# A change to a kernel

A Trainium2 kernel in raw Bass. Each change is traced through the code before it is run; then its result is given, and at the end why.

## The inputs

From the reference program:

~~~python
D_MODEL = 2048
BATCH = 1
SEQ = 512
DEPTH = 1
CHUNK = 64
W_A = D_MODEL // 2
W_B = D_MODEL // 2
D_MIX = W_A + W_B
H_A = 8
D_K = W_A // H_A
D_V = W_A // H_A
CONV_WIDTH = 31
N_IN = 4 * W_A + 3 * W_B
EPS = 1e-6
LB_FLOOR = 1e-30
kernel_name = "hgrn2_conformer_hybrid_trunk"
_drawn_inputs = setup_inputs
def setup_inputs(seed: int = 0) -> dict:
    key = jax.random.key(seed)
    ks = jax.random.split(key, 12)
    f32 = jnp.float32
    x = jax.random.normal(ks[0], (BATCH, SEQ, D_MODEL), f32)
    pre_norm_g = 1.0 + 0.05 * jax.random.normal(ks[1], (DEPTH, D_MODEL), f32)
    post_norm_g = 1.0 + 0.05 * jax.random.normal(ks[2], (DEPTH, D_MODEL), f32)
    w_in = jax.random.normal(ks[3], (DEPTH, D_MODEL, N_IN), f32) * D_MODEL ** -0.5
    lb_logits = 0.5 * jax.random.normal(ks[4], (DEPTH, W_A), f32)
    hg_norm_g = 1.0 + 0.05 * jax.random.normal(ks[5], (DEPTH, D_V), f32)
    dw_kernel = jax.random.normal(ks[6], (DEPTH, CONV_WIDTH, W_B), f32) * CONV_WIDTH ** -0.5
    dw_bias = 0.02 * jax.random.normal(ks[7], (DEPTH, W_B), f32)
    conv_ln_g = 1.0 + 0.05 * jax.random.normal(ks[8], (DEPTH, W_B), f32)
    conv_ln_b = 0.02 * jax.random.normal(ks[9], (DEPTH, W_B), f32)
    w_out = jax.random.normal(ks[10], (DEPTH, D_MIX, D_MODEL), f32) * D_MIX ** -0.5
    return {"x": x, "pre_norm_g": pre_norm_g, "post_norm_g": post_norm_g, "w_in": w_in,
            "lb_logits": lb_logits, "hg_norm_g": hg_norm_g, "dw_kernel": dw_kernel,
            "dw_bias": dw_bias, "conv_ln_g": conv_ln_g, "conv_ln_b": conv_ln_b, "w_out": w_out}
def setup_inputs(seed=0):
    import zlib
    import numpy as np
    out = dict(_drawn_inputs(seed))
    spreads = {}
    factors = {'dw_bias': 3.836, 'conv_ln_g': 2.777, 'conv_ln_b': 7.651}
    for name, (base, spread) in spreads.items():
        noise = np.random.default_rng([zlib.crc32(name.encode()), seed]).standard_normal(out[name].shape)
        drawn = base * np.exp(spread * noise) if base else spread * noise
        out[name] = __import__('jax').numpy.asarray(drawn.astype(out[name].dtype))
    for name, factor in factors.items():
        out[name] = (out[name] * factor).astype(out[name].dtype)
    return out
~~~

## The kernel

This version passes the check below. Parts that the changes do not touch are left out, as marked.

~~~python
from contextlib import ExitStack
import concourse.bass as bass
from concourse import mybir
def build_layer(nc, x, pre_norm_g, post_norm_g, w_in, lb_logits, hg_norm_g, dw_kernel, dw_bias,
                conv_ln_g, conv_ln_b, w_out, out):
    fp32, fp32r, i8 = mybir.dt.float32, mybir.dt.float32r, mybir.dt.int8
    ALU, ACT, AX = mybir.AluOpType, mybir.ActivationFunctionType, mybir.AxisListType
    ds = bass.ds
    P = 128
    _, T, D = x.shape
    W_A = lb_logits.shape[1]
    W_B = dw_bias.shape[1]
    TAPS = dw_kernel.shape[1]
    H = W_A // P
    J = W_B // P
    KT = D // P
    HK = KT // 2
    TT = T // P
    UW = HK * P
    RING = 4
# ... lines 21 to 24 left out
    AHEAD = 2
    CONV_T, HEAD_T = 3, 4
    CONV_U, HEAD_U = 2 * CONV_T, 2 * HEAD_T
    N_HEAD = J * CONV_U
    N_OUT = N_HEAD + H * HEAD_U
    CHUNKS = D // 512
    OUT_U = (W_A + W_B) // (2 * P)
    N_END = N_OUT + CHUNKS * OUT_U
# ... lines 33 to 36 left out
    LEVELS = [64, 32, 16, 8, 4, 2]
    NL = len(LEVELS)
    COPIES = NL + 1
    WHOLE = 2
    HALF = T // 2
    PAIRS = [0, 1, 2] + [H // 2 + q for q in range(J // 2)] + [3]
    MIX_AT = [2 * q + r for q in PAIRS for r in range(2)]
    ctx = ExitStack()
    with ctx:
        def sb(name, shape, dt=fp32):
            return ctx.enter_context(nc.sbuf_tensor(name, shape, dt))
        def sems(names):
            return [ctx.enter_context(nc.semaphore(n)) for n in names.split()]
        h_hi = sb("h_hi", [P, KT * T], fp32r)
        h_lo = sb("h_lo", [P, KT * T], fp32r)
        w_raw = sb("w_raw", [P, RING * UW])
        w_hi = sb("w_hi", [P, RING * UW], fp32r)
        w_lo = sb("w_lo", [P, RING * UW], fp32r)
        mix = sb("mix", [P, KT * T])
        gates = sb("gates", [P, J * T])
        work = sb("work", [P, 21 * T])
        def part(n, k=1):
            return work[:, n * T:(n + k) * T]
        t1, t2, t3, t4 = (part(n) for n in range(4))
        bcum, key, qry, kmod = (part(n) for n in range(4, 8))
# ... lines 62 to 67 stand in the diff
        grow = work[0:KT, 0:P]
        gcol = work[:, T:T + KT]
# ... lines 70 to 76 stand in the diff
        HGC = NPAR * J
        tap = sb("tap", [P, 2 * (TAPS + 1)])
        lnp = sb("lnp", [P, 2])
        lbw = sb("lbw", [P, 4 * H])
        lbp = sb("lbp", [P, 3 * H])
        hcur = sb("hcur", [P, 3])
        ebl = sb("ebl", [P, TT])
        ssq = sb("ssq", [P, TT * CHUNKS])
# ... lines 85 to 90 stand in the diff
        def x_banks(tt):
            return bank(0, 4) if tt == 1 else bank(4, 4)
        def x_half(tt, half):
            return mix[:, tt * D + half * UW:tt * D + (half + 1) * UW].rearrange("p (k t) -> p k t", t=P)
        def h_half(h, tt, half):
            return h[:, :].rearrange("p (k t) -> p k t", t=T)[:, half * HK:(half + 1) * HK, tt * P:(tt + 1) * P]
        LV0, LV1, XB, OB = bank(4), bank(5), bank(6), bank(7)
        (x_in0, x_in1, x_in2, x_in3, gain_in, par_in, res_in, stored) = sems(
            "x_in0 x_in1 x_in2 x_in3 gain_in par_in res_in stored")
        x_in = [x_in0, x_in1, x_in2, x_in3]
        raw_in = sems("raw_in0 raw_in1 raw_in2 raw_in3")
        (hi_done, lo_done, unit_done) = sems("hi_done lo_done unit_done")
        (pool_c, ident_ready, masks_ready, par_t, par_ready, lb_v, lb_s) = sems(
            "pool_c ident_ready masks_ready par_t par_ready lb_v lb_s")
        (gain_t, gain_col, eps_ready, x_ss, x_rst, x_scaled, x_tr, x_norm, x_hi, x_lo) = sems(
            "gain_t gain_col eps_ready x_ss x_rst x_scaled x_tr x_norm x_hi x_lo")
        (ug_s, ug_taken, glu_ready, u_taken, gb_taken, tap_ready, tap_done, ysum_done) = sems(
            "ug_s ug_taken glu_ready u_taken gb_taken tap_ready tap_done ysum_done")
        (mean_done, cen_done, csq_done, vacc_done, var_done, lnr_s) = sems(
            "mean_done cen_done csq_done vacc_done var_done lnr_s")
        (ln_x, ln_v, ln_s, ln_sig) = sems("ln_x ln_v ln_s ln_sig")
        (gate_taken, gate_s, gate_ls, gate_sig, gate_ready) = sems(
            "gate_taken gate_s gate_ls gate_sig gate_ready")
        (hc_ready, f_s, f_v, f_la, key_ready, q_taken, v_taken) = sems(
            "hc_ready f_s f_v f_la key_ready q_taken v_taken")
        (pair_d, pair_e, lev_d, lev_e, lev_ready, kdec_e, kdec_ready, qdec_e, qdec_ready, ebl_ready) = sems(
# ... lines 117 to 124 stand in the diff
        def cut(t, m, odd):
            return t.rearrange("p (g two m) -> p g two m", two=2, m=m)[:, :, odd, :]
        def pair_exp(first):
# ... lines 128 to 133 stand in the diff
        def run_pairs(m):
            return [(2 * m * r, m * r) for r in range(P // (2 * m))]
        def held(eng, value):
            return value if isinstance(value, int) else eng.to_reg(value)
        @block.sync
        def _(sp):
            def load_unit(n, slot, src, width):
                sp.dma_start(w_raw[:, slot * UW:(slot + 1) * UW].rearrange("p (k c) -> p k c", c=width),
                             src.rearrange("(k p) c -> p k c", p=P)).then_inc(raw_in[slot], 16)
            def in_unit(n, slot, half, col):
                load_unit(n, slot, w_in[0, half * UW:(half + 1) * UW, ds(col, P)], P)
            def conv_loads(i, first=False):
                for r in range(2):
                    for s in range(CONV_U):
# ... lines 148 to 152 left out
                        if first and m == RING:
                            par_loads()
                        if not (first and m < RING):
                            cut_before = held(sp, n - RING + 1)
                            sp.wait_ge(raw_in[m % RING], 16)
                            sp.wait_ge(lo_done, cut_before)
                        in_unit(n, m % RING, s % 2, CONV_COLS[s // 2] + (2 * i + r) * P)
# ... lines 160 to 175 left out
            with sp.Fori(0, H) as h:
                for u in range(HEAD_U):
                    n = N_HEAD + HEAD_U * h + u
                    cut_before = held(sp, n - RING + 1)
                    sp.wait_ge(raw_in[u % RING], 16)
                    sp.wait_ge(lo_done, cut_before)
                    in_unit(n, u % RING, u % 2, HEAD_COLS[u // 2] + h * P)
            with sp.Fori(0, CHUNKS) as c:
                for s in range(OUT_U):
                    n = N_OUT + OUT_U * c + s
                    cut_before = held(sp, n - RING + 1)
                    sp.wait_ge(raw_in[s % RING], 16)
                    sp.wait_ge(lo_done, cut_before)
                    load_unit(n, s % RING, w_out[0, 2 * P * PAIRS[s]:2 * P * (PAIRS[s] + 1), ds(c * 512, 512)], 512)
            parts = 0
            for tt in range(TT):
# ... lines 192 to 197 left out
        def _(pool):
# ... lines 199 to 204 left out
            link(g.memset(ones[:], 1.0))
            link(g.memset(ident[:], 1.0))
            g.affine_select(out=ident[:], in_=ident[:], pattern=[[-1, P]], compare_op=ALU.is_equal,
                            fill=0.0, base=0, channel_multiplier=1).then_inc(ident_ready, 1)
            link(g.memset(mask[:], 1))
            def lo_unit(n, s):
                pool.wait_ge(hi_done, n + 1)
                a = slice(s * UW, (s + 1) * UW)
                g.tensor_tensor(w_lo[:, a], w_raw[:, a], w_hi[:, a].bitcast(fp32), ALU.subtract).then_inc(lo_done, 1)
# ... lines 214 to 225 stand in the diff
                                           channel_multiplier=1)
                return g.affine_select(out=w, in_=w, pattern=then, compare_op=ALU.is_ge, fill=0.0, base=base,
                                       channel_multiplier=-1)
            PEEL = 3
            for n in range(PEEL * RING):
                lo_unit(n, n % RING)
                if 4 <= n < 4 + NL - WHOLE + 1:
                    link(mask_step(n - 4, False))
                    link(mask_step(n - 4, True))
            g.memset(probs, 0.0).then_inc(masks_ready, 1)
            with pool.Fori(PEEL, N_END // RING) as i:
                for s in range(RING):
                    lo_unit(RING * i + s, s)
# ... lines 239 to 246 stand in the diff
                A(w_hi[:, a], w_raw[:, a], ACT.Copy).then_inc(hi_done, 1)
            def softplus_of_abs(src, tmp, sem, base):
                A(tmp, src, ACT.Abs).then_inc(sem, 1)
                act.wait_ge(sem, base + 1)
                A(tmp, tmp, ACT.Exp, scale=-1.0).then_inc(sem, 1)
                act.wait_ge(sem, base + 2)
# ... lines 253 to 262 left out
            def x_hi_part(tt, half):
                act.wait_ge(x_norm, 2 * tt + half + 1)
                A(h_half(h_hi, tt, half), x_half(tt, half), ACT.Copy).then_inc(x_hi, 1)
# ... lines 266 to 268 left out
            hi_unit(0, 0, 0, first=True)
            x_hi_part(0, 0)
            hi_unit(1, 1, 0, first=True)
# ... lines 272 to 275 left out
            hi_unit(2, 2, 0, first=True)
            x_stats(3)
            hi_unit(3, 3, 0, first=True)
# ... lines 279 to 282 left out
            A(lbw[:, 0:H], lbw[:, 0:H], ACT.Exp).then_inc(lb_s, 1)
            act.wait_ge(lb_v, 5)
            A(lbp[:, 0:H], lbw[:, H:2 * H], ACT.Ln, scale=-1.0, bias=1.0).then_inc(lb_s, 1)
            A(lbw[:, 3 * H:4 * H], lbw[:, 2 * H:3 * H], ACT.Ln).then_inc(lb_s, 1)
            def take_gb(j):
                act.wait_ge(unit_done, CONV_U * (j + 1))
                A(gates[:, ds(j * T, T)], bank(gb_bank[0]), ACT.Copy).then_inc(gb_taken, 1)
            def conv_channel(j, r, q0, first, start):
                for s in range(CONV_U):
                    m = CONV_U * r + s + AHEAD
                    if not (start and m < RING):
                        hi_unit(CONV_U * j + s + AHEAD, m % RING, q0 + m // RING)
# ... lines 295 to 311 left out
            def ln_square(j):
# ... lines 313 to 315 left out
                A((t1, t2)[j % 2], mix[:, (H + j) * T:(H + j + 1) * T], ACT.Square).then_inc(csq_done, 1)
# ... lines 317 to 321 left out
            def ln_tile(j, s):
                if s == 0:
                    act.wait_ge(ln_v, 7 * j + 2)
                    A(t3, t1, ACT.Abs).then_inc(ln_s, 1)
                    A(t4, gates[:, ds(j * T, T)], ACT.Abs).then_inc(ln_s, 1)
# ... lines 327 to 333 left out
            def own(h, u, first):
                base = N_HEAD + HEAD_U * h
                if u == 2:
                    act.wait_ge(unit_done, base + 2)
                    if not first:
                        act.wait_ge(head_done, h - 1) if not isinstance(h, int) or h > 1 else None
# ... lines 340 to 351 left out
                if u == 4:
                    act.wait_ge(unit_done, base + 4)
                    if not first:
                        act.wait_ge(lev_done, 4 * h - 3)
                    A(qry, bank(1), ACT.Copy, scale=Q_SCALE).then_inc(q_taken, 1)
# ... lines 357 to 359 left out
                if u == 5:
# ... lines 361 to 364 left out
                    A(cut(kmod, 1, 1), cut(kmod, 1, 1), ACT.Exp).then_inc(lev_e, 1)
                    A(cut(kmod, 1, 0), cut(key, 1, 0), ACT.Copy).then_inc(lev_e, 1)
                    if not first:
                        act.wait_ge(st_done, h)
                        act.wait_ge(st_v, 3 * h)
                    for c in range(TT - 1):
                        A(kdec[:, c * P:(c + 1) * P], bcum[:, c * P:(c + 1) * P], ACT.Exp, scale=-1.0,
                          bias=bcum[:, (c + 1) * P - 1:(c + 1) * P]).then_inc(kdec_e, 1)
                    A(ebl[:, 0:TT - 1], bcum.rearrange("p (c t) -> p c t", t=P)[:, 0:TT - 1, P - 1], ACT.Exp).then_inc(ebl_ready, 1)
                if u == 6:
                    if not first:
                        act.wait_ge(o_done, h)
                    A(qdec[:, P:T], bcum[:, P:T], ACT.Exp).then_inc(qdec_e, 1)
                    act.wait_ge(unit_done, base + 6)
                    A(vals, bank(0), ACT.Copy).then_inc(v_taken, 1)
                    act.wait_ge(pair_d, h + 1)
                    A(pair_exp(first), pair_exp(first), ACT.Exp).then_inc(pair_e, 1)
            def late(g, u, first):
                if u == 0:
                    act.wait_ge(unit_done, N_HEAD + HEAD_U * (g + 1))
                    if not first:
                        act.wait_ge(head_done, g)
                    A(sgate, bank(1), ACT.Copy).then_inc(gate_taken, 1)
                    act.wait_ge(gate_taken, g + 1)
                    softplus_of_abs(sgate, t4, gate_s, 3 * g)
                if u == 1:
                    act.wait_ge(vt_done, g + 1)
                    A(vals, XB, ACT.Copy).then_inc(vt_taken, 1)
                    act.wait_ge(gate_ls, g + 1)
                    A(t4, t4, ACT.Exp).then_inc(gate_sig, 1)
                if u == 2:
                    act.wait_ge(kt_done, g + 1)
                    A(kdec[:, 0:T - P], XB[:, 0:T - P], ACT.Copy).then_inc(kt_taken, 1)
                if u == 6:
                    act.wait_ge(o_done, g + 1)
# ... lines 400 to 413 stand in the diff
                    gb_bank[0] = 1
                    take_gb(J - 1)
                own(0, u, True)
                if u >= 6:
                    for j in range(J // 2 * (u - 6), J // 2 * (u - 5)):
# ... lines 419 to 425 stand in the diff
                    own(h, u, False)
                    if u in (4, 5):
                        ln_tile(h - 1, u - 4)
            head_rest(1, True)
            with act.Fori(2, H) as h:
                head_rest(h, False)
            def mix_hi(at):
                m = MIX_AT[at]
                act.wait_ge(unit_done, N_OUT - 1 if at < HK else N_OUT)
                if m < H:
                    act.wait_ge(head_done, m + 1)
                else:
# ... lines 438 to 451 stand in the diff
                out_hi(0, s)
                late(H - 1, s, False)
                if s in (2, 3):
                    ln_tile(J - 1, s - 2)
                for at in {0: (6, 7), 1: (8, 9), 2: (10, 11), 3: (12,), 5: (13, 14), 7: (15,)}.get(s, ()):
                    mix_hi(at)
                if s == 5:
                    act.dma_start(gates[:, 0:D], post_norm_g[0].partition_broadcast(P)).then_inc(gain_in, 16)
            for c in range(1, CHUNKS):
                for s in range(OUT_U):
                    out_hi(c, s)
                    if c == 1 and s == 0:
                        act.wait_ge(mlo_done, KT)
                        for tt in range(TT):
# ... lines 466 to 469 left out
            for tt in range(TT):
                take_sq(CHUNKS - 1, tt)
                act.wait_ge(y_ssum, tt + 1)
                A(rst[:, tt:tt + 1], rst[:, TT + tt:TT + tt + 1], ACT.Ln, scale=1.0 / D, bias=EPSB).then_inc(y_rs, 1)
# ... lines 474 to 476 left out
        def _(dve):
# ... lines 478 to 481 left out
            def x_scale(tt):
                dve.wait_ge(x_rst, tt + 1)
                for half in range(2):
                    a = mix[:, tt * D + half * UW:tt * D + (half + 1) * UW]
                    V.tensor_scalar(a, a, rst[:, tt:tt + 1], None, ALU.mult).then_inc(x_scaled, 1)
            def x_gain(tt, half):
                dve.wait_ge(x_tr, 2 * tt + half + 1)
                g = gcol[:, half * HK:(half + 1) * HK].rearrange("p (k one) -> p k one", one=1)
                V.tensor_tensor(x_half(tt, half),
                                x_banks(tt)[:, half * UW:(half + 1) * UW].rearrange("p (k t) -> p k t", t=P),
                                g.broadcast_to([P, HK, P]), ALU.mult).then_inc(x_norm, 1)
            def x_lo_part(tt, half):
# ... lines 494 to 499 stand in the diff
            x_scale(0)
            x_gain(0, 0)
            x_scale(1)
            x_gain(0, 1)
            x_gain(1, 0)
# ... lines 505 to 519 left out
            V.tensor_tensor(lbw[:, 0:H], lgt, lgt, ALU.subtract).then_inc(lb_v, 1)
            dve.wait_ge(lb_s, 1)
            V.reciprocal(lbw[:, H:2 * H], lbw[:, 0:H]).then_inc(lb_v, 1)
            dve.wait_ge(lb_v, 2)
            V.tensor_tensor(lbw[:, 0:H], lbw[:, 0:H], lbw[:, H:2 * H], ALU.mult).then_inc(lb_v, 1)
            dve.wait_ge(lb_v, 3)
            V.tensor_tensor(lbw[:, H:2 * H], lbw[:, 0:H], lbw[:, 0:H], ALU.subtract).then_inc(lb_v, 1)
            dve.wait_ge(lb_v, 4)
            V.tensor_scalar(lbw[:, 2 * H:3 * H], lbw[:, H:2 * H], LB_FLOOR, 2.0 ** 50, ALU.max, ALU.mult).then_inc(lb_v, 1)
            dve.wait_ge(lb_s, 3)
            V.tensor_scalar(lbp[:, H:2 * H], lbw[:, 3 * H:4 * H], LN2_50, None, ALU.subtract).then_inc(lb_v, 1)
            dve.wait_ge(lb_v, 6)
            V.tensor_tensor(lbp[:, 2 * H:3 * H], lbp[:, 0:H], lbp[:, H:2 * H], ALU.subtract).then_inc(lb_v, 1)
            def conv_taps(j, r, a, b):
                acc = bank(2 + r)
                tp = tap[:, r * (TAPS + 1):(r + 1) * (TAPS + 1)]
                for w in range(a, b):
                    src = apad[r][:, w:w + T]
                    if w == 0:
                        V.tensor_scalar(acc, src, tp[:, 0:1], tp[:, TAPS:TAPS + 1], ALU.mult, ALU.add).then_inc(tap_done, 1)
                    else:
                        dve.wait_ge(tap_done, TAPS * j + w)
                        dst = acc if w < TAPS - 1 else mix[:, ds((H + j) * T, T)]
                        V.scalar_tensor_tensor(dst, src, tp[:, w:w + 1], acc, ALU.mult, ALU.add).then_inc(tap_done, 1)
            def add_to_sum(j, first):
                dve.wait_ge(tap_done, TAPS * (j + 1))
                y = mix[:, ds((H + j) * T, T)]
# ... lines 547 to 556 left out
            def conv_channel(j, r, first, second):
                for s in range(CONV_U):
                    if s == 2:
                        dve.wait_ge(ug_s, 3 * (j + 1))
                        V.scalar_tensor_tensor(glu, bank((3 * r) % 2), 0.0, glu, ALU.min, ALU.subtract).then_inc(ug_taken, 1)
# ... lines 562 to 578 left out
            def centre():
                dve.wait_ge(mean_done, 1)
                for j in range(J):
                    y = mix[:, (H + j) * T:(H + j + 1) * T]
# ... lines 583 to 592 left out
            def ln_tile(j, s, first):
                y = mix[:, ds((H + j) * T, T)]
# ... lines 595 to 603 left out
                if s == 1:
                    dve.wait_ge(ln_s, 4 * (j + 1))
                    V.scalar_tensor_tensor(t3, t1, 0.0, t3, ALU.min, ALU.subtract).then_inc(ln_v, 1)
                    V.scalar_tensor_tensor(t4, gb, 0.0, t4, ALU.min, ALU.subtract).then_inc(ln_v, 1)
                    dve.wait_ge(ln_v, 7 * j + 4)
                    V.tensor_tensor(t3, t3, t4, ALU.add).then_inc(ln_v, 1)
# ... lines 610 to 614 left out
            def own(h, u, first):
                base = N_HEAD + HEAD_U * h
                if u == 2:
                    if not first:
                        dve.wait_ge(f_la, 3 * h)
                    V.tensor_copy(hcur[:, :], lbp[:, :].rearrange("p (n j) -> p n j", j=H)[:, :, h]).then_inc(hc_ready, 1)
                    dve.wait_ge(f_s, 3 * (h + 1))
                    V.scalar_tensor_tensor(t2, bank(0), 0.0, t1, ALU.min, ALU.subtract).then_inc(f_v, 1)
                    V.scalar_tensor_tensor(t3, bank(0), 0.0, t1, ALU.max, ALU.add).then_inc(f_v, 1)
                if u == 3:
# ... lines 625 to 633 left out
                    for c in range(TT):
                        v = slice(c * P, (c + 1) * P)
                        V.tensor_tensor_scan(bcum[:, v], ones[:, :], t2[:, v], 0.0, ALU.mult, ALU.add).then_inc(f_v, 1)
                    dve.wait_ge(f_v, 8 * h + 8)
                    level_diffs(0, 4)
                if u == 4:
                    level_diffs(4, 6)
                    V.tensor_tensor(cut(kmod, 1, 1), cut(bcum, 1, 0), cut(bcum, 1, 1), ALU.subtract).then_inc(lev_d, 1)
# ... lines 642 to 646 left out
                if u == 6:
# ... lines 648 to 650 left out
                    V.tensor_tensor(cut(kmod, 1, 1), cut(kmod, 1, 1), cut(key, 1, 1), ALU.mult)
# ... lines 652 to 655 left out
                    V.tensor_tensor(pair_exp(first), cut(bcum, 1, 1)[:, :, 0], cut(bcum, 1, 0)[:, :, 0], ALU.subtract).then_inc(pair_d, 1)
                if u == 7:
# ... lines 658 to 661 left out
                    odd = cut(qry, 1, 1)[:, :, 0]
                    V.tensor_tensor(odd, odd, pair_exp(first), ALU.mult).then_inc(lev_ready, 1)
            def level_diffs(a, b):
                for n in range(a, b):
                    m = LEVELS[n]
                    even, odd = cut(bcum, m, 0), cut(bcum, m, 1)
                    ref = even[:, :, m - 1:m].broadcast_to([P, T // (2 * m), m])
                    V.tensor_tensor(cut(lev[n], m, 0), ref, even, ALU.subtract)
                    V.tensor_tensor(cut(lev[n], m, 1), odd, ref, ALU.subtract).then_inc(lev_d, 1)
            def level_times(h, a, b, odd, what):
                for n in range(a, b):
                    m = LEVELS[n]
                    dve.wait_ge(lev_e, 8 * h + n + 1)
                    V.tensor_tensor(cut(lev[n], m, odd), cut(lev[n], m, odd), cut(what, m, odd), ALU.mult)
            def take_scores(g, k, src):
                if k:
                    copied = held(dve, COPIES * g + k)
# ... lines 679 to 685 stand in the diff
                    for s, o in run_pairs(m):
                        ins = V.tensor_copy(probs[s:s + m, :].rearrange("p (c t) -> p c t", t=P)[:, :, s + m:s + 2 * m],
# ... lines 688 to 695 stand in the diff
                    V.scalar_tensor_tensor(t4, sgate, 0.0, t4, ALU.min, ALU.subtract).then_inc(gate_ls, 1)
                if u == 2:
                    dve.wait_ge(gate_sig, g + 1)
                    V.tensor_tensor(sgate, sgate, t4, ALU.mult).then_inc(gate_ready, 1)
                if 1 <= u <= 4:
                    scored = held(dve, 4 * g + u)
                    used = held(dve, g)
                    dve.wait_ge(masks_ready, 1)
                    dve.wait_ge(lev_done, scored)
                    if u == 1 and not first:
                        dve.wait_ge(o_done, used)
                    for k, src in ((0, LV0),) if u == 1 else ((2 * u - 3, LV0), (2 * u - 2, LV1)):
                        take_scores(g, k, src)
                if u == 4:
                    dve.wait_ge(st_done, g + 1)
                    if not first:
                        dve.wait_ge(o_done, g)
                    V.tensor_copy(state[:, 0:P], XB[:, 0:P]).then_inc(st_v, 1)
                    dve.wait_ge(ebl_ready, g + 1)
                    for c in range(1, TT - 1):
# ... lines 716 to 721 stand in the diff
                    dve.wait_ge(on_done, g + 1)
                    dve.wait_ge(gate_ready, g + 1)
                    V.scalar_tensor_tensor(mix[:, ds(g * T, T)], t1, par[:, HGC:HGC + 1], sgate, ALU.mult, ALU.mult).then_inc(head_done, 1)
            for u in range(HEAD_U):
                if u < 4:
                    finish_conv(J - 1, 1, u, False)
# ... lines 728 to 733 left out
            def head_rest(h, first):
                for u in range(HEAD_U):
                    late(h - 1, u, first)
# ... lines 737 to 739 left out
            head_rest(1, True)
            with dve.Fori(2, H) as h:
                head_rest(h, False)
            def mix_lo(at):
                m = MIX_AT[at]
                dve.wait_ge(mhi_done, at + 1)
# ... lines 746 to 752 stand in the diff
                V.tensor_tensor(mix[:, tt * D + c * 512:tt * D + (c + 1) * 512], bank(4 * (c % 2) + tt),
                                gates[:, c * 512:(c + 1) * 512], ALU.mult).then_inc(y_taken, 1)
            for at in range(6):
                mix_lo(at)
            for s in range(OUT_U):
                late(H - 1, s, False)
                if s in (2, 3, 4):
                    ln_tile(J - 1, s - 2, False)
                for at in {0: (6, 7), 1: (8, 9), 2: (10, 11), 3: (12,), 5: (13, 14), 7: (15,)}.get(s, ()):
                    mix_lo(at)
            dve.wait_ge(gain_in, 32)
            for c in range(CHUNKS - 1):
                for tt in range(TT):
# ... lines 766 to 774 stand in the diff
                    y = mix[:, tt * D + a:tt * D + b]
                    V.scalar_tensor_tensor(y, y, rst[:, tt:tt + 1], work[:, 4 * T + tt * D + a:4 * T + tt * D + b],
                                           ALU.mult, ALU.add).then_inc(y_out, 1)
        @block.tensor
        def _(pe):
            mm = nc.tensor.matmul
            pe.wait_ge(ident_ready, 1)
# ... lines 782 to 795 left out
            def project_half(n, th):
# ... lines 797 to 800 left out
                for lo in range(2):
                    if lo:
                        pe.wait_ge(x_lo, 2 * half + 2 if th == 0 else 2 * TT)
                    for k in range(HK):
                        kt = half * HK + k
                        wh = w_hi[:, n * UW + k * P:n * UW + (k + 1) * P]
                        wl = w_lo[:, n * UW + k * P:n * UW + (k + 1) * P]
                        hh, hl = h_hi[:, kt * T:(kt + 1) * T][:, v], h_lo[:, kt * T:(kt + 1) * T][:, v]
                        if lo:
                            ins = mm(bank(b)[:, v], wh, hl, start=False, stop=kt == KT - 1)
                        else:
                            mm(bank(b)[:, v], wh, hh, start=kt == 0, stop=False)
                            mm(bank(b)[:, v], wl, hh, start=False, stop=False)
# ... lines 814 to 825 left out
            last = 3 * J + 1
            nc.tensor.transpose(bank(2)[:, 0:P], stage[:, 0:P], ident[:, :])
            nc.tensor.transpose(bank(2)[:, P:2 * P], stage[:, P:2 * P], ident[:, :])
            nc.tensor.transpose(bank(2)[:, 2 * P:2 * P + last], stage[0:last, 2 * P:3 * P], ident[0:last, 0:last]).then_inc(par_t, 1)
            project_half(3, 0)
            for n in range(RING):
                project_half(n, 1)
            def project(n, slot, half, b):
                pe.wait_ge(lo_done, n + 1)
                for k in range(HK):
                    kt = half * HK + k
                    wh = w_hi[:, slot * UW + k * P:slot * UW + (k + 1) * P]
                    wl = w_lo[:, slot * UW + k * P:slot * UW + (k + 1) * P]
                    hh, hl = h_hi[:, kt * T:(kt + 1) * T], h_lo[:, kt * T:(kt + 1) * T]
                    mm(bank(b), wh, hh, start=kt == 0, stop=False)
                    mm(bank(b), wh, hl, start=False, stop=False)
                    ins = mm(bank(b), wl, hh, start=False, stop=kt == KT - 1)
                ins.then_inc(unit_done, 1)
            def conv_channel(j, r, first):
                for s in range(CONV_U):
# ... lines 846 to 850 left out
                        pe.wait_ge(ug_taken, j + 1)
                    if first and s < RING:
                        continue
                    project(CONV_U * j + s, (CONV_U * r + s) % RING, s % 2, (3 * r + s // 2) % 2)
            conv_channel(0, 0, True)
            conv_channel(1, 1, False)
            with pe.Fori(1, J // 2) as i:
                conv_channel(2 * i, 0, False)
                conv_channel(2 * i + 1, 1, False)
            def slot(g, u, first):
                if u == 0:
                    pe.wait_ge(lev_ready, g + 1)
                    if not first:
                        pe.wait_ge(probs_done, COPIES * g)
                    for c in range(TT):
                        v = slice(c * P, (c + 1) * P)
                        ins = mm(LV0[:, v], kmod[:, v], qry[:, v], start=True, stop=True)
                    ins.then_inc(lev_done, 1)
                    pe.wait_ge(v_taken, g + 1)
                    if not first:
                        pe.wait_ge(rs_s, 2 * g)
                    for c in range(TT):
                        ins = nc.tensor.transpose(XB[:, c * P:(c + 1) * P], vals[:, c * P:(c + 1) * P], ident[:, :])
                    ins.then_inc(vt_done, 1)
                if 1 <= u <= 3:
                    pe.wait_ge(probs_done, COPIES * g + 2 * u - 1)
                    for n in (2 * u - 2, 2 * u - 1):
                        m = LEVELS[n]
                        for c in range(TT):
                            v, odd = slice(c * P, (c + 1) * P), slice(c * P // 2, (c + 1) * P // 2)
                            lv = (LV0, LV1)[n % 2][:, odd]
                            if n < WHOLE:
                                for s, o in run_pairs(m):
                                    ins = mm(lv[s:s + m, o:o + m], lev[n][:, v][:, s:s + m],
                                             lev[n][:, v][:, s + m:s + 2 * m], start=True, stop=True)
                                continue
                            ins = mm(lv.rearrange("p (g m) -> p g m", m=m), lev[n][:, v],
                                     cut(lev[n][:, v], m, 1), start=True, stop=True)
                    ins.then_inc(lev_done, 1)
                if u == 1:
                    pe.wait_ge(vt_taken, g + 1)
                    pe.wait_ge(kdec_ready, g + 1)
                    for c in range(TT - 1):
                        ins = nc.tensor.transpose(XB[:, c * P:(c + 1) * P], kdec[:, c * P:(c + 1) * P], ident[:, :])
                    ins.then_inc(kt_done, 1)
                if u == 3:
                    pe.wait_ge(kt_taken, g + 1)
                    for c in range(TT - 1):
                        v = slice(c * P, (c + 1) * P)
                        ins = mm(XB[:, v], kdec[:, v], vals[:, v], start=True, stop=True)
                    ins.then_inc(st_done, 1)
                if u == 5:
                    pe.wait_ge(probs_done, COPIES * (g + 1))
                    pe.wait_ge(st_v, (TT - 1) * (g + 1))
                    pe.wait_ge(qdec_ready, g + 1)
                    if not first:
                        pe.wait_ge(head_done, g)
                    for c in range(TT):
                        v = slice(c * P, (c + 1) * P)
                        ins = mm(OB[:, v], vals[:, v], probs[:, v], start=True, stop=c == 0)
                        if c:
# ... lines 912 to 919 stand in the diff
                        pe.wait_ge(u_taken, J) if first else pe.wait_ge(v_taken, h)
                    if u == 2:
                        pe.wait_ge(gb_taken, J) if first else pe.wait_ge(gate_taken, h)
                    if u == 4:
                        pe.wait_ge(f_v, 8 * h + 2)
                    if u == 6:
                        pe.wait_ge(q_taken, h + 1)
                    project(N_HEAD + HEAD_U * h + u, u % RING, u % 2, (u // 2) % 2)
                    if not first:
                        slot(h - 1, u, second)
                    if first and u == 4:
                        pe.wait_ge(ysum_done, J)
                        mm(bank(2), ones[:, :], lnr, start=True, stop=True).then_inc(mean_done, 1)
                    if first and u == HEAD_U - 1:
                        pe.wait_ge(vacc_done, J)
                        mm(bank(3), ones[:, :], t3, start=True, stop=True).then_inc(var_done, 1)
            head(0, True, False)
            head(1, False, True)
            with pe.Fori(2, H) as h:
                head(h, False, False)
            def out_products(c, s, tt):
                for k in range(2):
                    a = slice((2 * s + k) * T + tt * P, (2 * s + k) * T + (tt + 1) * P)
                    w = slice((s % RING) * UW + k * 512, (s % RING) * UW + (k + 1) * 512)
                    o = bank(4 * (c % 2) + tt)
                    mm(o, h_hi[:, a], w_hi[:, w], start=s == 0 and k == 0, stop=False)
                    mm(o, h_hi[:, a], w_lo[:, w], start=False, stop=False)
                    ins = mm(o, h_lo[:, a], w_hi[:, w], start=False, stop=s == OUT_U - 1 and k == 1)
                return ins
            for c in range(CHUNKS):
                for s in range(OUT_U):
                    n = N_OUT + OUT_U * c + s
                    if N_END - n <= RING:
                        break
                    if c == 0:
                        slot(H - 1, s, False)
                    if c == 0 and s == 0:
                        pe.wait_ge(gate_taken, H)
                    if s == 0 and c >= 2:
                        pe.wait_ge(y_sq, TT * (c - 1))
                    pe.wait_ge(lo_done, n + 1)
                    if c == 0:
                        pe.wait_ge(mlo_done, 2 * s + 2)
                    for tt in range(TT):
                        ins = out_products(c, s, tt)
                        if s == OUT_U - 1 and tt < TT - 1:
                            ins.then_inc(y_mm, 1)
                    ins.then_inc(unit_done, 1)
            for tt in range(TT):
                for s in range(OUT_U - RING, OUT_U):
                    pe.wait_ge(lo_done, N_END - OUT_U + s + 1)
                    ins = out_products(CHUNKS - 1, s, tt)
                ins.then_inc(y_mm, 1)
_INS = ["x", "pre_norm_g", "post_norm_g", "w_in", "lb_logits", "hg_norm_g", "dw_kernel", "dw_bias",
        "conv_ln_g", "conv_ln_b", "w_out"]
def kernel(**inputs):
# ... lines 976 to 980 left out
    for name in _INS:
        a = np.ascontiguousarray(inputs[name])
        arrays[f"in_{name}"] = a
        args.append(nc.dram_tensor(f"in_{name}", a.shape, mybir.dt.from_np(a.dtype), kind="ExternalInput").ap())
    shape = inputs["x"].shape
    args.append(nc.dram_tensor("out_y", shape, mybir.dt.float32, kind="ExternalOutput").ap())
# ... lines 987 to 989 left out
~~~

## The check

Each version is built for the chip and then run in the instruction-level simulator with its race detector on. The run must end, and the outputs must be finite and agree with the reference within bounds. A version can fail by a data race, a semaphore race, a deadlock, NaN or inf, wrong values, a read of memory that it has not written, or a refusal by the build. The simulator fills memory that was never written with NaN and refuses most reads of bytes that still belong to an earlier tile.

## Change 1, to the kernel above

~~~diff
--- before.py
+++ after.py
@@ -62,6 +62,10 @@
         lev = [part(8 + n) for n in range(NL)]
         kdec, qdec, vals, probs, sgate, lnr = (part(n) for n in range(14, 20))
         state = part(20)
+        SQ_U = 6
+        sq_slot = (SQ_U + 3) % RING
+        sq_hi = w_hi[:, sq_slot * UW:sq_slot * UW + T]
+        sq_lo = w_hi[:, sq_slot * UW + T:sq_slot * UW + 2 * T]
         PADW = TAPS - 1 + T
         apad = [work[:, 10 * T + r * PADW:10 * T + (r + 1) * PADW] for r in range(2)]
         glu = kdec
@@ -70,7 +74,8 @@
         stage = work[:, 4 * T:4 * T + 3 * P]
         ident = sb("ident", [P, P])
         ones = sb("ones", [P, P])
-        mask = sb("mask", [P, (NL - WHOLE) * HALF + T], i8)
+        ones_r = sb("ones_r", [P, P], fp32r)
+        mask = sb("mask", [P, (NL - WHOLE) * P // 2 + P], i8)
         NPAR = TAPS + 4
         par = sb("par", [P, NPAR * J + 1])
         par3 = par[:, 0:NPAR * J].rearrange("p (n j) -> p n j", j=J)
@@ -85,6 +90,7 @@
         rst = sb("rst", [P, 2 * TT])
         epsb = sb("epsb", [P, 1])
         EPSB = epsb[:, 0:1]
+        near_mask = mask[:, (NL - WHOLE) * P // 2:]
         banks = ctx.enter_context(nc.psum_tensor("banks", [P, 8 * 512], fp32))
         def bank(n, k=1):
             return banks[:, n * 512:(n + k) * 512]
@@ -117,8 +123,8 @@
             "pair_d pair_e lev_d lev_e lev_ready kdec_e kdec_ready qdec_e qdec_ready ebl_ready")
         (lev_done, vt_done, vt_taken, kt_done, kt_taken, probs_done) = sems(
             "lev_done vt_done vt_taken kt_done kt_taken probs_done")
-        (st_done, st_v, o_done, osq_done, norm_done, rs_s, on_done, head_done) = sems(
-            "st_done st_v o_done osq_done norm_done rs_s on_done head_done")
+        (st_done, st_v, o_done, osq_done, osq_hi, norm_done, rs_s, on_done, head_done) = sems(
+            "st_done st_v o_done osq_done osq_hi norm_done rs_s on_done head_done")
         (mhi_done, mlo_done, y_mm, y_taken, y_sq, y_ssum, y_rs, y_out) = sems(
             "mhi_done mlo_done y_mm y_taken y_sq y_ssum y_rs y_out")
         block = ctx.enter_context(nc.Block())
@@ -128,6 +134,8 @@
             return (t4 if first else t2)[:, 0:HALF]
         def runs(t, m):
             return t.rearrange("p (g m) -> p g m", m=m)
+        def every_block(m):
+            return m.rearrange("p (one t) -> p one t", one=1).broadcast_to([P, TT, m.shape[1]])
         def out_parts(tt):
             w = 512 if tt == TT - 1 else D
             return [(a, a + w) for a in range(0, D, w)]
@@ -214,12 +222,12 @@
             def mask_step(n, second):
                 if n < NL - WHOLE:
                     m = LEVELS[WHOLE + n]
-                    w = mask[:, n * HALF:(n + 1) * HALF].rearrange("p (b g m) -> p b g m", b=TT, m=m)
-                    first, then = [[0, TT], [-2 * m, P // (2 * m)], [0, m]], [[0, TT], [2 * m, P // (2 * m)], [0, m]]
+                    w = mask[:, n * P // 2:(n + 1) * P // 2].rearrange("p (g m) -> p g m", m=m)
+                    first, then = [[-2 * m, P // (2 * m)], [0, m]], [[2 * m, P // (2 * m)], [0, m]]
                     base = m - 1
                 else:
-                    w = mask[:, (NL - WHOLE) * HALF:(NL - WHOLE) * HALF + T].rearrange("p (b g m) -> p b g m", b=TT, m=2)
-                    first, then = [[0, TT], [-2, P // 2], [0, 2]], [[0, TT], [2, P // 2], [1, 2]]
+                    w = near_mask.rearrange("p (g m) -> p g m", m=2)
+                    first, then = [[-2, P // 2], [0, 2]], [[2, P // 2], [1, 2]]
                     base = 0
                 if not second:
                     return g.affine_select(out=w, in_=w, pattern=first, compare_op=ALU.is_ge, fill=0.0, base=0,
@@ -239,8 +247,10 @@
         @block.scalar
         def _(act):
             A = nc.scalar.activation
-            def hi_unit(n, slot, q, first=False):
+            def hi_unit(n, slot, q, first=False, squares=None):
                 act.wait_ge(raw_in[slot], 16 * (q + 1))
+                if squares is not None:
+                    act.wait_ge(norm_done, squares)
                 if not first:
                     act.wait_ge(unit_done, n - RING + 1)
                 a = slice(slot * UW, (slot + 1) * UW)
@@ -400,14 +410,17 @@
                     act.wait_ge(gate_ready, g + 1)
                     act.wait_ge(ln_v, 7 * g + 6)
                     A(t4, OB, ACT.Square).then_inc(osq_done, 1)
+                    act.wait_ge(osq_done, 2 * g + 1)
+                    A(sq_hi, t4, ACT.Copy).then_inc(osq_hi, 1)
                 if u == 7:
                     act.wait_ge(norm_done, g + 1)
                     A(t1, XB, ACT.Ln, scale=1.0 / P, bias=EPSB).then_inc(rs_s, 1)
                     act.wait_ge(rs_s, 2 * g + 1)
                     A(t1, t1, ACT.Exp, scale=-0.5).then_inc(rs_s, 1)
-            def head_step(h, u, q0):
+            def head_step(h, u, q0, squares=None):
                 base = N_HEAD + HEAD_U * h
-                hi_unit(base + u + AHEAD, (u + AHEAD) % RING, q0 + (u + AHEAD) // RING)
+                hi_unit(base + u + AHEAD, (u + AHEAD) % RING, q0 + (u + AHEAD) // RING,
+                        squares=squares if u == SQ_U + 1 else None)
             for u in range(HEAD_U):
                 head_step(0, u, N_HEAD // RING)
                 if u == 0:
@@ -419,7 +432,7 @@
                         ln_square(j)
             def head_rest(h, first):
                 for u in range(HEAD_U):
-                    head_step(h, u, N_HEAD // RING + 2 * h)
+                    head_step(h, u, N_HEAD // RING + 2 * h, squares=h)
                     if first and u == 0:
                         ln_rstd()
                     late(h - 1, u, first)
@@ -438,14 +451,17 @@
                     act.wait_ge(ln_v, 7 * (m - H + 1))
                 A(h_hi[:, at * T:(at + 1) * T], mix[:, m * T:(m + 1) * T], ACT.Copy).then_inc(mhi_done, 1)
             def take_sq(c, tt):
-                act.wait_ge(y_taken, TT * c + tt + 1)
+                if c < CHUNKS - 1:
+                    act.wait_ge(y_taken, TT * c + tt + 1)
+                else:
+                    act.wait_ge(y_mm, (TT - 1) * c + tt + 1)
                 if c:
                     act.wait_ge(y_sq, TT * (c - 1) + tt + 1)
                 A(part(tt), bank(4 * (c % 2) + tt), ACT.Square, accum_out=ssq[:, tt * CHUNKS + c:tt * CHUNKS + c + 1]).then_inc(y_sq, 1)
             def out_hi(c, s):
                 n = N_OUT + OUT_U * c + s + AHEAD
                 if n < N_END:
-                    hi_unit(n, n % RING, n // RING)
+                    hi_unit(n, n % RING, n // RING, squares=H if (c, s) == (0, SQ_U + 1) else None)
             for at in range(6):
                 mix_hi(at)
             for s in range(OUT_U):
@@ -494,6 +510,8 @@
                 dve.wait_ge(x_hi, 2 * tt + half + 1)
                 V.tensor_tensor(h_half(h_lo, tt, half), x_half(tt, half), h_half(h_hi, tt, half).bitcast(fp32),
                                 ALU.subtract).then_inc(x_lo, 1)
+            dve.wait_ge(ident_ready, 1)
+            V.tensor_copy(ones_r[:, :], ones[:, :])
             dve.wait_ge(gain_t, 1)
             V.tensor_copy(gcol, bank(0)[:, 0:KT]).then_inc(gain_col, 1)
             dve.wait_ge(gain_col, 1)
@@ -679,7 +697,8 @@
                     dve.wait_ge(masks_ready, 1)
                     dve.wait_ge(probs_done, copied)
                 if k == 0:
-                    V.copy_predicated(probs, mask[:, (NL - WHOLE) * HALF:(NL - WHOLE) * HALF + T], src).then_inc(probs_done, 1)
+                    V.copy_predicated(probs.rearrange("p (c t) -> p c t", t=P), every_block(near_mask),
+                                      src.rearrange("p (c t) -> p c t", t=P)).then_inc(probs_done, 1)
                     return
                 m = LEVELS[k - 1]
                 if k <= WHOLE:
@@ -688,8 +707,10 @@
                                             src[s:s + m, 0:HALF].rearrange("p (c t) -> p c t", t=P // 2)[:, :, o:o + m])
                     ins.then_inc(probs_done, 1)
                     return
-                V.copy_predicated(cut(probs, m, 1), runs(mask[:, (k - 1 - WHOLE) * HALF:(k - WHOLE) * HALF], m),
-                                  runs(src[:, 0:HALF], m)).then_inc(probs_done, 1)
+                n = k - 1 - WHOLE
+                V.copy_predicated(probs.rearrange("p (c g two m) -> p c g two m", c=TT, two=2, m=m)[:, :, :, 1, :],
+                                  every_block(mask[:, n * P // 2:(n + 1) * P // 2]).rearrange("p c (g m) -> p c g m", m=m),
+                                  src[:, 0:HALF].rearrange("p (c g m) -> p c g m", c=TT, m=m)).then_inc(probs_done, 1)
             def late(g, u, first):
                 if u == 1:
                     dve.wait_ge(gate_s, 3 * (g + 1))
@@ -716,6 +737,9 @@
                         dve.wait_ge(st_v, (TT - 1) * g + c)
                         V.scalar_tensor_tensor(state[:, c * P:(c + 1) * P], state[:, (c - 1) * P:c * P], ebl[:, c:c + 1],
                                                XB[:, c * P:(c + 1) * P], ALU.mult, ALU.add).then_inc(st_v, 1)
+                if u == 6:
+                    dve.wait_ge(osq_hi, g + 1)
+                    V.tensor_tensor(sq_lo, t4, sq_hi.bitcast(fp32), ALU.subtract).then_inc(osq_done, 1)
                 if u == 7:
                     dve.wait_ge(rs_s, 2 * (g + 1))
                     V.tensor_tensor(t1, OB, t1, ALU.mult).then_inc(on_done, 1)
@@ -746,7 +770,9 @@
                 a = slice(at * T, (at + 1) * T)
                 V.tensor_tensor(h_lo[:, a], mix[:, m * T:(m + 1) * T], h_hi[:, a].bitcast(fp32), ALU.subtract).then_inc(mlo_done, 1)
             def take_y(c, tt):
-                if tt < TT - 1 or c == CHUNKS - 1:
+                if c == CHUNKS - 1:
+                    dve.wait_ge(y_sq, TT * c + tt + 1)
+                elif tt < TT - 1:
                     dve.wait_ge(y_mm, (TT - 1) * c + tt + 1)
                 else:
                     dve.wait_ge(unit_done, N_OUT + OUT_U * (c + 1))
@@ -766,9 +792,9 @@
                     take_y(c, tt)
             dve.wait_ge(res_in, 16 * TT)
             for tt in range(TT):
-                take_y(CHUNKS - 1, tt)
                 dve.wait_ge(y_sq, TT * (CHUNKS - 1) + tt + 1)
                 V.tensor_reduce(rst[:, TT + tt:TT + tt + 1], ssq[:, tt * CHUNKS:(tt + 1) * CHUNKS], AX.X, ALU.add).then_inc(y_ssum, 1)
+                take_y(CHUNKS - 1, tt)
                 dve.wait_ge(y_rs, 2 * (tt + 1))
                 dve.wait_ge(y_taken, TT * (CHUNKS - 1) + tt + 1)
                 for a, b in out_parts(tt):
@@ -912,8 +938,9 @@
                             ins = mm(OB[:, v], state[:, (c - 1) * P:c * P], qdec[:, v], start=False, stop=True)
                     ins.then_inc(o_done, 1)
                 if u == 6:
-                    pe.wait_ge(osq_done, g + 1)
-                    mm(XB, ones[:, :], t4, start=True, stop=True).then_inc(norm_done, 1)
+                    pe.wait_ge(osq_done, 2 * (g + 1))
+                    mm(XB, ones_r[:, :], sq_hi, start=True, stop=False)
+                    mm(XB, ones_r[:, :], sq_lo, start=False, stop=True).then_inc(norm_done, 1)
             def head(h, first, second):
                 for u in range(HEAD_U):
                     if u == 0:
~~~

### Trace

1. The diff, hunk by hunk.
 - New `SQ_U`, `sq_slot`, `sq_hi`, `sq_lo`: views into `w_hi`.
 - New `ones_r` in fp32r; `mask` narrowed to one block; `near_mask` names its tail.
 - New semaphore `osq_hi`; new helper `every_block`.
 - `mask_step` drops the TT dimension.
 - `hi_unit` gains `squares`, a wait on `norm_done`; `head_step`, `head_rest` and `out_hi` pass it.
 - ACT `late` u=6 copies t4 to `sq_hi`.
 - `take_sq` for the last chunk waits on `y_mm`.
 - DVE fills `ones_r`, uses broadcast masks, writes `sq_lo` at u=6, and makes `take_y` follow `y_sq` in the last chunk.
 - PE slot u=6 becomes two fp32r matmuls into XB.

2. Constants: P=128, T=512, D=2048, H=J=8, TT=4, UW=1024, RING=4, N_HEAD=48, N_OUT=48+64=112, OUT_U=8, N_END=144. `sq_slot` = 9%4 = 1. `sq_hi` is w_hi columns 1024 to 1535 and `sq_lo` is 1536 to 2047, together the whole of ring slot 1.

3. Masks. Width is 4*64+128 = 384, and `near_mask` is 256 to 383. For m=16, `w` is [128, 4, 16] and the pattern is [-32, 4],[0, 16], so shapes agree; for m=2 it is [128, 32, 2] with [-4, 32],[0, 2]. No term depended on the block index before, since its step was 0. In `take_scores` every operand is [P, 4, 64/m, m]. Destination steps are 128, 2m, 1; source steps are 64, m, 1; the mask has step 0 over c. Each has three free dimensions, and a step of 0 is on an input only. `masks_ready` still precedes the reads. Values are unchanged.

4. `ones_r`. DVE waits `ident_ready`, which Pool increments after the linked memset of `ones`. The copy has no increment. PE reads `ones_r` after `osq_done` 2(g+1), whose last increment is a much later DVE instruction, and the DVE queue is strict FIFO. Ones are exact in fp32r, and hi plus lo carries t4. Both matmuls target one XB bank, start then accumulate, 512 columns: legal.

5. Semaphore counts. ACT brings `osq_done` to 2g+1 and waits for it; DVE brings it to 2g+2 only after `osq_hi` g+1. Can ACT's next Square overtake the DVE increment? ACT waits `norm_done` g+1 first, and PE gives that only after `osq_done` 2g+2. The values are ordered.

6. Is slot 1 free when the head loop writes it? Middle trip h=4, base=80, g=3. Slot 1 holds unit 85 (u=5), and its successor is unit 89. ACT at u=6 waits `o_done` 4. PE increments that in `slot(3, 5)`, which `head` runs after `project(85, ...)`. The Trainium skill's TensorE page says matmuls complete in program order, so unit 85 has been read in full. Pool's read of w_hi for unit 85 precedes through `lo_done`. Unit 89 enters in `head_step(h, 7)` behind `norm_done` 4, after both matmuls have read sq_hi and sq_lo. For the loop this holds, and h=1 and h=7 behave alike.

7. Does the same hold for g=7, which runs in the output loop? There the PE order differs. For c=0 each trip does `slot(H - 1, s, False)` first and then, lower down, `ins = out_products(c, s, tt)`. At s=5:
 - `slot(7, 5)` ends with `ins.then_inc(o_done, 1)`, so o_done becomes 8.
 - Then come `lo_done` 118, `mlo_done` 12, and unit n=117, with 117%4 = 1. It reads `w_hi[:, 1024:1536]` at k=0 and `w_hi[:, 1536:2048]` at k=1, for four tt.
 - Only its end raises `unit_done` to 118.
 So `o_done` 8 comes before unit 117's reads of slot 1, not after.

8. Does another ACT wait cover unit 117 before the sq_hi write? ACT at s=6:
 - `out_hi(0, 6)` is `hi_unit(120, 0, 30)`, with `unit_done` >= 120-4+1 = 117. That covers units 0 to 116 only. `squares` is None there.
 - `late(7, 6)` waits `o_done` 8, `gate_ready` 8 and `ln_v` 55, then does the Square and its own `osq_done` 15.
 - gate_ready comes from DVE at u=2, and ln_v from `ln_tile(J - 1, ...)` at s=2 to 4. Neither waits on unit 117.
 - ACT's earlier `mix_hi(13)` and `mix_hi(14)` at s=5 wait `unit_done` N_OUT = 112 and `ln_v` or `head_done`.
 None requires `unit_done` 118. `A(sq_hi, t4, ACT.Copy)` is therefore unordered with the 24 matmuls of unit 117. DVE's `sq_lo` write needs only `osq_hi` 8, so it is unordered with the k=1 reads as well.

9. Might the new `squares` wait repair this? It is `hi_unit(121, 1, ...)` at (0, 7) waiting `norm_done` 8, which protects the squares from the next weights. It does not protect unit 117's weights from the squares. PE meets `slot(7, 6)` after unit 117, but that orders its reads of the squares, not the ACT write. The missing order stands. If the write lands early, the last heads' w_out rows in chunk 0 are replaced by squares.

10. Deadlock question: ACT's Square waits `ln_v` 7g+6, while DVE's late u=6 now waits `osq_hi`, which follows that Square. If the sixth increment stands in DVE's `ln_tile` s=2, and that runs after `late` at u=6 of the head loop, a cycle would close. The lines placing the sixth increment and the loop's call are left out. In the output loop s=2 runs at trip 4, so no cycle arises there. This remains open and cannot carry the verdict.

11. Remaining waits at u=6 and 7. `norm_done` needs project base+6, whose hi unit was issued at u=4, so the new wait in unit base+9 has no cycle of its own. DVE reads t4 for sq_lo before `head_done`, and ACT's next write of t4 in late u=0 waits `head_done`. That closes.

12. The last chunk. `y_mm` reaches 9 over chunks 0 to 2, and chunk 3 adds one per tt, so waits 10 to 13 match. DVE `take_y(3, tt)` waits `y_sq` 13+tt, so ACT and DVE do not read one bank together. PE is on another bank by then. The reduce precedes `take_y` and needs only ssq. No fault.

13. Weighing: the unordered write into slot 1 against unit 117 follows from printed lines on every schedule, since no wait of ACT reaches `unit_done` 118. The possible cycle at h=1 would come earlier but rests on unseen lines. The forecast is a data race on w_hi between PE's reads of unit 117 and ACT's `sq_hi` write, with DVE's `sq_lo` in the same position.

Verdict before the run: it fails with a data race (chance of passing: 5 in 100).

### Result

The version failed with a data race.

~~~text
RaceCondition: Single-core race (core 0)
WRITE(w_hi) without proper synchronization with prior op READ(w_hi) which is Pool instruction #138, but this WRITE is only synchronized with Pool instructions through #137.
Prior Instruction I-459 :  PL TensorTensor wait:S[hi_done]>=R[Pool_tmp_456] out=[dt.float32r@w_lo_set+1024:[[4096, 128], [1, 1024]]] in=[dt.float32@w_raw_set+1024:[[4096, 128], [1, 1024]], dt.float32@w_hi_set+1024:[[4096, 128], [1, 1024]]] op=AluOpType.subtract  update:S[lo_done]++1
Current Instruction I-1212 : ACT Activation wait:S[osq_done]>=15 out=[dt.float32r@w_hi_set+1024:[[4096, 128], [1, 512]]] in=[dt.float32@work_set+1536:[[10752, 128], [1, 512]], 0, 1, 0] func=ActivationFunctionType.Copy  update:S[osq_hi]++1
~~~

## Trying a fix

Step 8 found it. I-1212, waiting `osq_done` 15, is the g=7 `sq_hi` copy at offset 1024, slot 1. Pool's I-459 is another reader there, for unit 117; PE reads `lo_done` 118 before using that unit, so waiting `unit_done` 118 covers both.

~~~diff
--- before.py
+++ after.py
@@ -412,4 +412,5 @@
                     A(t4, OB, ACT.Square).then_inc(osq_done, 1)
                     act.wait_ge(osq_done, 2 * g + 1)
+                    act.wait_ge(unit_done, N_HEAD + HEAD_U * (g + 1) + SQ_U)
                     A(sq_hi, t4, ACT.Copy).then_inc(osq_hi, 1)
                 if u == 7:
~~~

For g=7 the wait is 48+64+6=118, after unit 117 and its Pool read; DVE follows through `osq_hi`. PE finishes unit 117 before `slot(7, 6)`, needing only `lo_done` 118 and `mlo_done` 12, so no cycle closes. In the head loop the same count precedes `o_done`. The main risk is a later fault that the race hid, for instance in the changed last chunk, where the printed counts match. Chance of passing: 88 in 100.

The patched version passed the check.

The pass confirms the missing order; it was not run on a chip. The patch cures the fault: `unit_done` 118 binds at g=7 and is redundant for heads 0 to 6, where `project` precedes `o_done`. It gives up running that ACT copy beside unit 117's matmuls. The forecast's "needing only `lo_done` 118 and `mlo_done` 12" holds from `o_done` 8 onward; before that, `slot(7, 5)` also waits for `probs_done`, `st_v`, `qdec_ready` and `head_done`.

## Why change 1 failed

The code's semaphores give the rule: with no drain or barrier between them, a write needs a wait covering every earlier reader on another engine. Before the change, only `hi_unit` wrote slot 1 in these loops, and its `unit_done` wait covered the previous unit; the squares stayed in `t4`. After it, the g=7 copy writes slot 1 behind `o_done` 8, which `slot(7, 5)` raises before PE reads unit 117, and no wait of ACT before the copy covers that unit's readers.

A chip would be exposed too: the Trainium skill's overview says engines order only through semaphores, and unsynced access to the same memory is a real hazard. Whether it corrupts the output there was not tested.

The trace in hindsight. The trace's forecast was right, and steps 7 and 8 decided it. They named PE as the reader; the message names Pool, whose read of unit 117 step 8 did not examine for the same missing wait.

Step 9 is false in "the last heads' w_out rows": `PAIRS[5]` is 6, so unit 117 holds rows 1536 to 1791, which belong to convolution channels 4 and 5.

Step 3 is false in "every operand is [P, 4, 64/m, m]": for k=0 it is [P, 4, 128].

Step 13's "no wait of ACT reaches `unit_done` 118" holds only up to the copy: `hi_unit(121, 1, ...)` at s=7 waits for 118, which is too late to protect unit 117.

Step 10 rested on left-out lines. The reported instruction belongs to head 7, so heads 0 to 6 had passed this point and its suspected cycle at h=1 did not occur. The patched version keeps the order of `ln_v`, `osq_hi` and the Square there, and it ran to the end.

To carry over. When a ring slot is borrowed as scratch on the strength of one loop's order, recheck the peeled last trip in the next loop, where the signal may precede the slot's last read. Check every engine that reads the slot, including the one that derives the low part.
